# A change to a kernel

A Trainium2 kernel in raw Bass. Each change is traced through the code before it is run; then its result is given, and at the end why.

## The inputs

From the reference program:

~~~python
D_MODEL = 1024
BATCH = 1
SEQ = 256
DEPTH = 1
DEC_BATCH = 1
DEC_SEQ = 256
PAST_LEN = 128
PLE_DIM = 256
EPS = 1e-6
CONV_K = 4
SSD_HEADS = 16
SSD_HEAD_DIM = 64
SSD_INNER = SSD_HEADS * SSD_HEAD_DIM
SSD_GROUPS = 4
SSD_STATE = 128
SSD_XBC = SSD_INNER + 2 * SSD_GROUPS * SSD_STATE
SSD_CHUNK = 128
GDN_HEADS = 8
GDN_HEAD_DIM = 128
GDN_INNER = GDN_HEADS * GDN_HEAD_DIM
GDN_CHUNK = 64
PEER_HEADS = 8
PEER_KEYS = 128
PEER_EXPERTS = PEER_KEYS * PEER_KEYS
PEER_QDIM = 256
PEER_TOPK = 16
PEER_BLOCK = 128
IN_SIZES = (SSD_INNER, SSD_XBC, 2 * SSD_HEADS, 3 * GDN_INNER, GDN_INNER, 2 * GDN_HEADS, 2 * GDN_HEADS, D_MODEL, D_MODEL)
IN_COLS = sum(IN_SIZES)
IN_SPLITS = tuple(int(s) for s in np.cumsum(IN_SIZES)[:-1])
kernel_name = 'hybrid_bissd_bigdn_peer_encoder'
~~~

The reference program's inputs, by name, type and shape:

~~~text
x_prompt: float32 [1, 256, 1024]
x_sample: float32 [1, 256, 1024]
p_prompt: float32 [1, 1, 256, 256]
p_sample: float32 [1, 1, 256, 256]
norm_mix: float32 [1, 1024]
w_in: float32 [1, 1024, 9280]
ssd_conv_w: float32 [1, 4, 2048]
ssd_conv_b: float32 [1, 2048]
ssd_a_log: float32 [1, 2, 16]
ssd_dt_bias: float32 [1, 2, 16]
ssd_d: float32 [1, 16]
ssd_norm: float32 [1, 1024]
w_ssd_out: float32 [1, 1024, 1024]
gdn_conv_w: float32 [1, 4, 3072]
gdn_a_log: float32 [1, 2, 8]
gdn_dt_bias: float32 [1, 2, 8]
gdn_norm: float32 [1, 128]
w_gdn_out: float32 [1, 1024, 1024]
w_out: float32 [1, 1024, 1024]
norm_ffn: float32 [1, 1024]
peer_query: float32 [1, 1024, 2048]
peer_keys: float32 [1, 8, 2, 128, 128]
expert_u: float32 [1, 16384, 1024]
expert_v: float32 [1, 16384, 1024]
norm_ple: float32 [1, 1024]
w_ple_gate: float32 [1, 1024, 1024]
w_ple_proj: float32 [1, 256, 1024]
norm_final: float32 [1024]
~~~

## The kernel

This version passes the check below. Parts that the changes do not touch are left out, as marked.

~~~python
import collections
import numpy as np
import concourse.bass as bass
from concourse import mybir
from concourse.alu_op_type import AluOpType as ALU
ACT = mybir.ActivationFunctionType
AX = mybir.AxisListType
F32 = mybir.dt.float32
F32R = mybir.dt.float32r
U32 = mybir.dt.uint32
P = 128
SEQS = 2
L = 256
T = SEQS * L
TT = T // P
# ... lines 16 to 23 left out
PEER_H, PEER_K, TOPK = 8, 128, 16
NHZ = 2 * PEER_H
HK = PEER_H * TOPK
CW = 512
N_CONV = (SSD_H * SSD_P + 2 * SSD_G * SSD_N + 3 * GDN_H * GDN_D) // P
NEG = -3.0e38
DENSE = 3
TD = DENSE * P
PICK = T // P - DENSE
# ... lines 33 to 45 left out
def squares():
# ... lines 47 to 50 left out
    return np.concatenate([np.broadcast_to(m[k], (P, P)).astype(np.float32) for k in SQUARES], axis=1)
# ... lines 52 to 54 left out
class Steps:
    def __init__(self, eng, sem):
        self.eng, self.sem, self.base, self.k, self.i, self.per = eng, sem, 0, 0, None, 0
# ... lines 58 to 62 left out
    def value(self):
        return self.base + self.k if self.i is None else self.i * self.per + (self.base + self.k)
    def done(self, ins):
        self.k += 1
        ins.then_inc(self.sem, 1)
        self.eng.wait_ge(self.sem, self.value())
# ... lines 69 to 74 left out
    def take(self, name, shape, dt=F32):
        size = 4 * int(np.prod(shape[1:]))
        size += -size % 32
        assert self.at + size <= self.end, (name, self.at + size - self.end)
        t = self.nc.alloc_sbuf_tensor_at(f"{name}_sb", shape, dt, offset=self.at)
        self.at += size
        return t
def bits32(x):
    return x.bitcast(F32)
# ... lines 84 to 93 left out
def build(nc, ins, outs):
# ... lines 95 to 97 left out
    def sem(name):
        m.sems.append(nc.alloc_semaphore(name=name))
        return m.sems[-1]
    def region(start, end):
        return Region(nc, base + int(start * KB), base + int(end * KB))
    m.sem, m.region = sem, region
# ... lines 104 to 111 left out
    m.h_region = lambda: Region(nc, h_at, h_at + 16 * KB)
    rows_at = r.at
    m.nh = r.take("n_high", [P, KT, T], F32R)
    m.nl = r.take("n_low", [P, KT, T], F32R)
# ... lines 116 to 118 left out
    m.ps = nc.alloc_psum_tensor("ps", [P, 8, CW], F32)
    m.gate_pre = nc.dram_tensor("gate_pre", (SIDE, P, T), F32, kind="Internal").ap()
    m.sum_rows = nc.dram_tensor("decay_sum_rows", (2 * SSD_H, T), F32, kind="Internal").ap()
# ... lines 122 to 136 left out
def sq_pair(m, name, mid):
    n = SQUARES.index(name)
    return m.sq[:, n:n + 2, :].unsqueeze(2).broadcast_to([P, 2, mid, P])
# ... lines 140 to 143 left out
class NormT:
# ... lines 145 to 147 left out
        (self.sq_done, self.ms_done, self.root_done, self.vec, self.scaled, self.turned, self.high_done, self.out_done) = (
            m.sem(f"{tag}_{x}") for x in ("squares_done", "mean_done", "root_done", "vector_steps", "scaled_done", "turned",
                                          "high_done", "low_done"))
    def act(self, act, ready=lambda tt: None, between=lambda: None):
        m = self.m
        for tt in range(TT):
            ready(tt)
            act.activation(self.xs[:, tt, :], m.h[:, tt, :], ACT.Square,
# ... lines 156 to 159 left out
        for kt in range(KT):
            act.wait_ge(self.turned, kt + 1)
            act.activation(m.nh[:, kt, :], m.ps[:, kt, :], ACT.Copy,
                           scale=m.colp[:, self.col + kt:self.col + kt + 1]).then_inc(self.high_done, 1)
    def dve(self, dve):
# ... lines 165 to 168 left out
        st.done(dve.reciprocal(m.stat[:, 0, :], m.stat[:, 2, :]))
# ... lines 170 to 172 left out
        for kt in range(KT):
            dve.wait_ge(self.high_done, kt + 1)
            dve.scalar_tensor_tensor(m.nl[:, kt, :], m.ps[:, kt, :], m.colp[:, self.col + kt:self.col + kt + 1],
                                     bits32(m.nh[:, kt, :]), ALU.mult, ALU.subtract).then_inc(self.out_done, 1)
# ... lines 177 to 184 left out
class NormTiles(NormT):
    def act(self, act, ready=lambda tt: None, between=lambda: None):
        m = self.m
        def squares(tt):
            ready(tt)
            act.activation(self.xs[:, tt, :], m.h[:, tt, :], ACT.Square,
# ... lines 191 to 200 left out
        for kt in range(KT):
            act.wait_ge(self.turned, kt + 1)
            act.activation(m.nh[:, kt, :], m.ps[:, kt, :], ACT.Copy,
                           scale=m.colp[:, self.col + kt:self.col + kt + 1]).then_inc(self.high_done, 1)
    def dve(self, dve, ready=lambda: None):
# ... lines 206 to 209 left out
        def scale(tt):
            dve.wait_ge(self.root_done, tt + 1)
            st.done(dve.reciprocal(m.stat[:, 0, tt:tt + 1], m.stat[:, 2, tt:tt + 1]))
# ... lines 213 to 220 left out
        for kt in range(KT):
            dve.wait_ge(self.high_done, kt + 1)
            dve.scalar_tensor_tensor(m.nl[:, kt, :], m.ps[:, kt, :], m.colp[:, self.col + kt:self.col + kt + 1],
                                     bits32(m.nh[:, kt, :]), ALU.mult, ALU.subtract).then_inc(self.out_done, 1)
def mixer_stages(nc, m):
# ... lines 226 to 229 left out
    m.ch = m.region(AT_CH, AT_WORK).take("channels", [P, N_CONV, T])
    r = m.region(AT_END - 4.25, AT_END)
    m.small = r.take("small", [P, TT, 64])
    m.decay = r.take("decay", [P, TT, 48])
# ... lines 234 to 244 left out
def project_stage(nc, m):
    m.vt = m.ch[:, CH_X:CH_X + 8, :].rearrange("p (t a) n -> p t (a n)", t=TT)
    m.kt = m.ch[:, CH_V:CH_V + 8, :].rearrange("p (t a) n -> p t (a n)", t=TT)
    norm = NormTiles(nc, m, m.region(AT_CH, AT_WORK), "mix_norm", COL_MIX)
    x_in = [m.sem(f"tokens{tt}_loaded") for tt in range(TT)]
# ... lines 250 to 256 stand in the diff
    FIRST = (CH_K, CH_Q)
    NORMS_AT = [c + NH + LAG for c in FIRST]
    SPREAD_AT = [t + 3 for t in NORMS_AT]
    DECAYS_AT = NORMS_AT[0] + 1
    ROWS_AT = DECAYS_AT + 2
# ... lines 262 to 277 stand in the diff
    part_in = [m.sem(f"w_first{h}_loaded") for h in range(2)]
    part_high, part_low = m.sem("w_first_high_done"), m.sem("w_first_low_done")
    ws_in, small_high, small_low = m.sem("w_small_loaded"), m.sem("w_small_high"), m.sem("w_small_low")
    high, low = m.sem("w_high_done"), m.sem("w_low_done")
    prod, taps0, conv, active = m.sem("channels_product"), m.sem("centre_tap"), m.sem("other_taps"), m.sem("channels_active")
    dve_s, gate_steps, act_small, dve_small = (m.sem(x) for x in ("conv_dve_steps", "small_dve_steps", "small_act", "small_dve"))
    exped, gate_out = m.sem("small_exps"), m.sem("gdn_decay_products")
    small_prod, small_out = m.sem("small_product"), m.sem("small_copied")
    small_staged, small_turned = m.sem("small_staged"), m.sem("small_turned")
# ... lines 287 to 292 stand in the diff
    par = m.colp[:, COL_CONV:COL_MIX].rearrange("p (c k) -> p c k", k=5)
    HALF = KT // 2
    def laid(t):
        return t if t < CH_K else t + 16 if t < CH_V else t + 16 if t < CH_Q else t - 8 if t < CH_B else t - 24
    def tap(t, k):
        return par[:, laid(t), k:k + 1]
# ... lines 299 to 305 left out
    def turn(g):
        n, r = divmod(g, 8)
        half, tt = divmod(r, TT)
        return (CH_X, CH_V, CH_K)[n], (m.xt, m.vt, m.kt)[n], half, tt
    def head_of(t):
        for n, c in enumerate(FIRST):
            if c <= t < c + NH:
                return n * NH + t - c
        return None
    def spreads_behind(t):
        if SPREAD_AT[0] <= t < SPREAD_AT[0] + NH:
            return [t - SPREAD_AT[0]]
        k = 2 * (t - SPREAD_AT[1])
        return [NH + n for n in (k, k + 1) if 0 <= n < NH] if t < N_CONV else [NH + n for n in range(max(k, 0), NH)]
    def spread_bank(n):
        return 5 if n < NH else 4 + n % 2
    with nc.Block() as block:
        @block.sync
        def _(sp):
# ... lines 325 to 341 left out
            sp.dma_start(m.rowp[:, :], m.ins["row_params"].broadcast_to([P, ROWS])).then_inc(const_in, 16)
# ... lines 343 to 347 left out
                load(c)
                if c == 14:
                    sp.wait_ge(rows_copied, 1)
                    sp.dma_start(m.sum_rows, sum_rows[:, :]).then_inc(rows_stored, 16)
            sp.wait_ge(rows_stored, 16)
# ... lines 353 to 361 stand in the diff
                pool.tensor_tensor(wl[:, 0, ks, :], w[:, 0, ks, :], bits32(wh[:, 0, ks, :]), ALU.subtract).then_inc(part_low, 1)
            pool.wait_ge(small_high, 1)
            pool.tensor_tensor(wsl[:, :, :], ws[:, :, :], bits32(wsh[:, :, :]), ALU.subtract).then_inc(small_low, 1)
            for c in range(1, CHUNKS):
                pool.wait_ge(high, c)
                pool.tensor_tensor(wl[:, c % 2, :, :], w[:, c % 2, :, :], bits32(wh[:, c % 2, :, :]), ALU.subtract).then_inc(low, 1)
                if c == 4:
                    pool.wait_ge(eye_in, 16)
                    pool.tensor_copy(rows[:, :, :], sq(m, "eye")[:, 0:NH].unsqueeze(2).broadcast_to([P, NH, P])).then_inc(made, 1)
        @block.tensor
        def _(pe):
            def tile_product(t, ready=lambda k: None):
# ... lines 374 to 377 left out
                if t >= BANKS:
                    pe.wait_ge(conv, t - BANKS + 1)
                products(pe, m.ps[:, t % BANKS, :], [(wh[:, j, k, f], wl[:, j, k, f]) for k in range(KT)],
# ... lines 381 to 385 left out
            def spreads(t):
                for n in spreads_behind(t):
                    if n == 0:
                        pe.wait_ge(made, 2)
                        pe.wait_ge(act_small, 1)
                    if n % NH == 0:
                        pe.wait_ge(split_l, n // NH + 1)
                    if n >= 1:
                        pe.wait_ge(scaled, n if n <= NH else n - 1)
                    for last, part in enumerate((norms_h, norms_l)):
                        ins = pe.matmul(m.ps[:, spread_bank(n), :], rows[:, n % NH, :], part[:, :], start=last == 0, stop=last == 1)
# ... lines 397 to 399 left out
            for t in range(N_CONV):
# ... lines 401 to 408 left out
                        last = pe.transpose(m.ps[:, 7, tt * 64:(tt + 1) * 64], small_t[:, tt * P:(tt + 1) * P], sq(m, "eye")[0:64, 0:64])
                    last.then_inc(small_turned, 1)
                k = head_of(t - LAG)
                if k is not None:
                    if k == 0:
# ... lines 414 to 423 stand in the diff
                    g = m.decay[:, :, :].rearrange("p t (a n) -> p t a n", n=16)
                    for n, mask in enumerate(("le", "ge", "gt", "lt")):
                        part = g[:, :, 1:3, :] if n % 2 else g[:, :, 0:3:2, :]
                        last = pe.matmul(m.ps[:, 5, n * P:(n + 1) * P].rearrange("p (t a n) -> p t a n", a=2, n=16), sq(m, mask), part,
                                         start=True, stop=True)
# ... lines 429 to 436 left out
                for g in turns_behind(t):
                    base, _, half, tt = turn(g)
                    if base == CH_K:
                        pe.wait_ge(scaled, 4 * half + 4)
                    else:
                        pe.wait_ge(active, base + 4 * half + 4)
# ... lines 443 to 446 left out
                    for a in range(4):
                        last = pe.transpose(m.ps[:, 6 + g % 2, a * P:(a + 1) * P],
                                            m.ch[:, base + half * 4 + a, tt * P:(tt + 1) * P], sq(m, "eye"))
# ... lines 450 to 452 left out
        def _(act):
            def split(c):
                act.wait_ge(w_in[c % 2], 16 * (c // 2 + c % 2))
                act.activation(wh[:, c % 2, :, :], w[:, c % 2, :, :], ACT.Copy).then_inc(high, 1)
            def first_weights():
                for h in range(2):
                    ks = slice(h * HALF, (h + 1) * HALF)
                    act.wait_ge(part_in[h], 16)
                    act.activation(wh[:, 0, ks, :], w[:, 0, ks, :], ACT.Copy).then_inc(part_high, 1)
                act.wait_ge(col_in, 16)
            def silu(t):
                ct = m.ch[:, t, :]
                act.wait_ge(conv, t + 1)
                act.activation(ct, ct, ACT.Silu).then_inc(active, 1)
# ... lines 467 to 475 stand in the diff
                        _, out, half, tt = turn(g)
                        act.wait_ge(turned, g + 1)
                        act.activation(out[:, tt, half * CW:(half + 1) * CW], m.ps[:, 6, :], ACT.Copy).then_inc(copied[0], 1)
            norm.act(act, lambda tt: act.wait_ge(x_in[tt], 16), first_weights)
            split(1)
            act.wait_ge(ws_in, 16)
            act.activation(wsh[:, :, :], ws[:, :, :], ACT.Copy).then_inc(small_high, 1)
            for t in range(N_CONV):
                if t:
                    copies(t - 1)
                if t == 2:
                    act.wait_ge(small_prod, 1)
                    act.activation(small_t[:, :], m.ps[0:64, 6, :], ACT.Copy).then_inc(small_staged, 1)
                if t == 3:
                    act.wait_ge(small_turned, 1)
                    act.activation(m.small[:, :, :], m.ps[:, 7, 0:TT * 64].rearrange("p (t n) -> p t n", n=64),
                                   ACT.Copy).then_inc(small_out, 1)
                act.wait_ge(prod, t + 1)
                act.activation(m.ch[:, t, :], m.ps[:, t % BANKS, :], ACT.Identity, bias=tap(t, 4), scale=tap(t, 2)).then_inc(taps0, 1)
# ... lines 495 to 498 left out
                if t == 3:
                    act.wait_ge(const_in, 32)
                    act.activation(tab[:, :], m.rowp[:, ROW_ALOG:ROW_ALOG + 48], ACT.Exp).then_inc(exped, 1)
                    act.wait_ge(gate_steps, 3)
                    act.activation(tmp[:, 2, :, :], tmp[:, 1, :, :], ACT.Exp).then_inc(exped, 1)
                    act.wait_ge(small_out, 1)
                    act.activation(m.small[:, :, 48:64], m.small[:, :, 48:64], ACT.Sigmoid)
                for n in range(2):
                    if t == NORMS_AT[n]:
                        act.wait_ge(summed, (n + 1) * NH)
                        act.activation(norms[:, :], m.ps[:, 4, :], ACT.Sqrt, bias=m.eps[:, 0:1]).then_inc(rooted, 1)
                    if t == NORMS_AT[n] + 1:
                        act.wait_ge(inverted, n + 1)
                        act.activation(norms_h[:, :], norms[:, :], ACT.Copy).then_inc(split_h, 1)
                if t == DECAYS_AT + 1:
                    act.wait_ge(gate_out, 1)
                    sums = m.ps[:, 5, :].rearrange("p (n t a c) -> p n t a c", n=4, t=TT, a=2)
                    for n in range(2):
                        act.activation(m.sums[:, :, n * SSD_H:(n + 1) * SSD_H], sums[:, n, :, 0, :], ACT.Copy)
# ... lines 518 to 521 left out
                if t == ROWS_AT:
                    act.wait_ge(rows_turned, 1)
                    act.activation(sum_rows[:, :], m.ps[0:2 * SSD_H, 6, :], ACT.Copy).then_inc(rows_copied, 1)
# ... lines 525 to 527 left out
        def _(dve):
            st, sm = Steps(dve, dve_s), Steps(dve, gate_steps)
            bias = m.rowp[:, ROW_BIAS:ROW_BIAS + 48].unsqueeze(1).broadcast_to([P, TT, 48])
            z, nz, e, s, q = (tmp[:, n, :, :] for n in range(5))
            def gates_first():
                dve.wait_ge(small_out, 1)
                dve.wait_ge(const_in, 32)
# ... lines 535 to 556 stand in the diff
                        _, out, half, tt = turn(g)
                        dve.wait_ge(turned, g + 1)
                        dve.tensor_copy(out[:, tt, half * CW:(half + 1) * CW], m.ps[:, 7, :]).then_inc(copied[1], 1)
            def scale(n):
                dve.wait_ge(spread, n + 1)
                c = m.ch[:, FIRST[n // NH] + n % NH, :]
                dve.scalar_tensor_tensor(c, c, 1.0 if n < NH else GDN_D ** -0.5, m.ps[:, spread_bank(n), :],
                                         ALU.mult, ALU.mult).then_inc(scaled, 1)
            norm.dve(dve, lambda: dve.wait_ge(col_in, 16))
# ... lines 566 to 573 stand in the diff
                        dve.reciprocal(norms[:, :], norms[:, :]).then_inc(inverted, 1)
                    if t == NORMS_AT[n] + 2:
                        dve.wait_ge(split_h, n + 1)
                        dve.tensor_tensor(norms_l[:, :], norms[:, :], bits32(norms_h[:, :]), ALU.subtract).then_inc(split_l, 1)
                if t == DECAYS_AT + 2:
                    dve.wait_ge(act_small, 1)
                    dve.tensor_scalar(m.ned[:, :, :, :], m.edk[:, 0:2, :, :], -1.0, None, ALU.mult)
                    for c in range(TS):
                        w = m.reach[:, c:TT:TS, :]
                        dve.tensor_tensor(w, w, m.small[:, c:TT:TS, c * SSD_H:(c + 1) * SSD_H], ALU.mult)
                if t == ROWS_AT + 2:
                    dve.wait_ge(rows_turned, 1)
                    forward, backward = m.sums[:, :, 0:SSD_H], m.sums[:, :, SSD_H:2 * SSD_H]
                    st.done(dve.tensor_tensor(backward, backward, forward, ALU.subtract))
                    dve.tensor_scalar(forward, forward, -1.0, None, ALU.mult)
                if t:
                    copies(t - 1)
                    for n in spreads_behind(t - 1):
# ... lines 592 to 597 stand in the diff
                    xx = x[:, :, 0:L - lo] if lo else x[:, :, hi:L]
                    op = dve.scalar_tensor_tensor(yy, xx, tap(t, k), yy, ALU.mult, ALU.add)
                    if n < 2:
                        st.done(op)
                    else:
# ... lines 603 to 607 left out
class SideGates:
    PER = 2
    TRIPS = 4
    def __init__(self, m, tag, first, second=None):
        self.m, self.first, self.two = m, first, second is not None
        r = m.h_region()
        self.w = r.take(f"{tag}_gate_w", [P, KT, P])
        slots = [[x.take(f"{tag}_gate_{part}{n}", [P, KT, P], F32R) for part in ("high", "low")] for n, x in enumerate((r, second)) if x]
        self.wh, self.wl = ([slots[b % len(slots)][part] for b in range(self.PER)] for part in range(2))
        self.out = r.take(f"{tag}_gate_out", [P, T])
        self.loaded, self.high_done, self.low_done, self.filled, self.copied, self.stored = (
            m.sem(f"{tag}_gate_{x}") for x in ("loaded", "high_done", "low_done", "product", "copied", "stored"))
    def sp(self, sp, beside=lambda q: None):
        n = self.PER * self.TRIPS
        sp.sem_inc(self.stored, 16)
        def load(q):
            chunk, f = divmod(self.first + q, 4)
            a, half = divmod(chunk, 2)
            src = self.m.ins["w_gates"][4 * a + 2 + half].rearrange("p (k n) -> p k n", n=CW)[:, :, f * P:(f + 1) * P]
            sp.dma_start(self.w[:, :, :], src).then_inc(self.loaded, 16)
        load(0)
        for q in range(n):
# ... lines 630 to 634 left out
            beside(q)
        sp.wait_ge(self.stored, 16 * (n + 1))
    def high(self, act, i, b):
# ... lines 638 to 640 left out
        elif i or b:
            act.wait_ge(self.filled, i * self.PER + b)
        act.activation(self.wh[b][:, :, :], self.w[:, :, :], ACT.Copy).then_inc(self.high_done, 1)
    def low(self, dve, i, b):
        dve.wait_ge(self.high_done, i * self.PER + (b + 1))
        dve.tensor_tensor(self.wl[b][:, :, :], self.w[:, :, :], bits32(self.wh[b][:, :, :]), ALU.subtract).then_inc(self.low_done, 1)
    def copy(self, act, i, b):
        hold(act, self.m, self.filled, i * self.PER + (b + 2))
        hold(act, self.m, self.stored, i * (16 * self.PER) + 16 * (b + 1))
        act.activation(self.out[:, :], self.m.ps[:, 7, :], ACT.Copy).then_inc(self.copied, 1)
    def pe(self, pe, i, b, first, last):
# ... lines 652 to 655 left out
        for n in range(first, last):
            k, part = divmod(n, 3)
            ins = pe.matmul(m.ps[:, 7, :], (self.wl if part == 2 else self.wh)[b][:, k, :], (m.nl if part == 1 else m.nh)[:, k, :],
# ... lines 659 to 661 left out
def ssd_stage(nc, m):
# ... lines 663 to 685 left out
    with nc.Block() as block:
        @block.sync
        def _(sp):
            rows = m.sum_rows.rearrange("(d h) t -> d h t", d=2)
            def load(g, s):
                for d in range(2):
                    src = rows[d, heads(g), s * L:(s + 1) * L].unsqueeze(0).broadcast_to([P, SSD_R, L])
                    sp.dma_start(sum_rows[s][:, d, :, :], src).then_inc(rows_in[s], 16)
            def beside(q):
# ... lines 695 to 700 left out
            side.sp(sp, beside)
        @block.scalar
        def _(act):
            def turned(g, s):
# ... lines 705 to 707 left out
                act.activation(bt[s][:, :, :], turns, ACT.Copy).then_inc(b_copied[s], 1)
            def backward(g, s):
# ... lines 710 to 712 left out
                for t in range(TS):
                    for h in range(SSD_R):
                        col = SSD_H + g * SSD_R + h
                        last = act.activation(mix[s][:, t, h, :], sc[s][:, 1, t, :], ACT.Copy, scale=m.small[:, TS * s + t, col:col + 1])
# ... lines 717 to 724 left out
            def states(g, s):
# ... lines 726 to 728 left out
                act.activation(state[s][:, :, :], far(s), ACT.Copy).then_inc(state_copied[s], 1)
# ... lines 730 to 745 left out
        def _(pool):
            def tokens(g, s):
# ... lines 748 to 750 left out
                reach = m.reach[:, TS * s:TS * s + TS, heads(g)].unsqueeze(3).broadcast_to([P, TS, SSD_R, SSD_P])
                pool.tensor_tensor(by_head(xw[s][:, :, :]), x, reach, ALU.mult).then_inc(x_done[s], 1)
                skip = m.rowp[:, ROW_D + g * SSD_R:ROW_D + (g + 1) * SSD_R].unsqueeze(1).unsqueeze(3)
                if g:
                    pool.wait_ge(out_done[s], g)
                pool.tensor_tensor(by_head(xd[s][:, :, :]), x, skip.broadcast_to([P, TS, SSD_R, SSD_P]), ALU.mult).then_inc(skip_done[s], 1)
# ... lines 757 to 818 left out
        def _(dve):
            st = Steps(dve, dve_s)
            def masks(g, s):
                dve.wait_ge(scored[s], g + 1)
                for d in range(2):
                    last = dve.tensor_tensor(sc[s][:, d, :, :], scores(s), sq(m, "ge" if d else "le").unsqueeze(1).broadcast_to([P, TS, P]),
                                             ALU.mult)
                last.then_inc(masked[s], 1)
            def limits(g, s):
                dve.wait_ge(rows_in[s], 32 * (g + 1))
                for t in range(TS):
                    for h in range(SSD_R):
                        col = SSD_H + g * SSD_R + h
                        forward, backward = (sum_rows[s][:, d, h, t * P:(t + 1) * P] for d in range(2))
                        last = dve.scalar_tensor_tensor(e[s][:, t, h, :], backward, m.sums[:, TS * s + t, col:col + 1], forward,
                                                        ALU.subtract, ALU.min)
# ... lines 835 to 865 left out
def gdn_stage(nc, m):
# ... lines 867 to 886 left out
    (staged, kq_done, stepped, summed, decayed, weighed, eye_laid, inv_done, turned, first_done, second_done, y_done, y_copied,
     masked, qk_copied, p_done, split_done, u_done, vn_done, kd_done, s_done, s_copied, ks_done, z_done, w_done, o_done, out_done) = (
        sems(x) for x in ("staged", "kq", "steps_made", "summed", "decayed", "weighed", "eye_laid",
# ... lines 890 to 909 left out
    with nc.Block() as block:
        @block.sync
        def _(sp):
            sp.dma_start(halves[:, :, :], m.ins["halves"].rearrange("p (n c) -> p n c", c=P)).then_inc(halves_in, 16)
            sp.wait_ge(nought_made, 1)
            def clear(q):
                sp.dma_start(m.g_dense[q * CLEAR:(q + 1) * CLEAR].rearrange("j i t -> i j t"),
                             nought[:, :].unsqueeze(1).broadcast_to([P, CLEAR, TD])).then_inc(cleared, 16)
            def beside(q):
# ... lines 919 to 930 left out
        def _(act):
            act.sem_inc(side.copied, 1)
            with act.Fori(0, TRIPS) as i:
# ... lines 934 to 941 left out
                for u in U:
                    act.wait_ge(summed[u], i + 2)
                    act.activation(e[u][:, :, :], whole4(u), ACT.Exp).then_inc(decayed[u], 1)
                for u in U:
                    act.wait_ge(kq_done[u], i + 1)
                    kk = whole(u).rearrange("p (c a n) -> p c a n", c=2, a=2)
                    act.activation(both(vn[u]), kk[:, :, 1, :], ACT.Copy).then_inc(qk_copied[u], 1)
                    hold(act, m, out_done[u], i + 1)
                    act.activation(invs[u][:, :, :], pair(sq(m, "eye")), ACT.Copy).then_inc(eye_laid[u], 1)
# ... lines 951 to 957 left out
                for lv in range(NL):
                    for u in U:
                        act.wait_ge(y_done[u], i * NL + (lv + 1))
                        act.activation(y[u], whole4(u)[:, 2:4, :], ACT.Copy).then_inc(y_copied[u], 1)
# ... lines 962 to 973 left out
                for u in U:
                    act.wait_ge(s_done[u], i + 1)
                    act.activation(st8[u], both(whole4(u)), ACT.Copy).then_inc(s_copied[u], 1)
# ... lines 977 to 982 left out
            for k in range(KT // 2):
                act.wait_ge(piece_in[k], 16)
                act.activation(m.first_high[:, k, :], m.first_w[:, k, :], ACT.Copy).then_inc(piece_high, 1)
# ... lines 986 to 1075 left out
        def _(pe):
            for u in U:
                pe.sem_inc(summed[u], 1)
                pe.sem_inc(ks_done[u], 1)
            pe.sem_inc(side.filled, 1)
            with pe.Fori(0, TRIPS) as i:
                for u in U:
# ... lines 1083 to 1087 left out
                    last.then_inc(summed[u], 1)
# ... lines 1089 to 1163 left out
class Stream:
# ... lines 1165 to 1171 left out
    def sp(self, sp, others=lambda n: None):
        for n in range(2 * len(self.chunks)):
            others(n)
            j, half = n % 2, KT // 2 * CW
# ... lines 1176 to 1181 left out
    def high(self, act, n):
# ... lines 1183 to 1188 left out
        act.activation(self.wh[:, j, :, :], self.w[:, j, :, :], ACT.Copy).then_inc(self.high_done, 1)
    def low(self, eng, n):
        j = n % 2
        eng.wait_ge(self.high_done, n + 1 - self.ready)
        eng.tensor_tensor(self.wl[:, j, :, :], self.w[:, j, :, :], bits32(self.wh[:, j, :, :]),
                          ALU.subtract).then_inc(self.low_done, 1)
# ... lines 1195 to 1230 left out
def merge_programs(m):
# ... lines 1232 to 1250 left out
    (silu, gated, squared, reduced, meaned, rooted, dve_s, scaled, turned, t_high, t_out, sig, mixed, m_high, m_low, added) = (
        m.sem(f"merge_{x}") for x in ("silu", "z_multiplied", "squared", "reduced", "meaned", "rooted", "dve_steps", "scaled",
# ... lines 1253 to 1301 left out
    def scalar(act):
        def squares(a, first):
            for tt in range(TT):
# ... lines 1305 to 1307 left out
                act.activation(sqs[:, tt % 2, :], y[a][:, tt, :], ACT.Square).then_inc(squared, 1)
# ... lines 1309 to 1329 left out
        for a in range(2):
            for kt in range(KT):
                act.wait_ge(turned, KT * a + kt + 1)
                col = COL_GDNN if a else COL_SSDN + kt
                act.activation(yh[:, kt, :], m.ps[:, kt, :], ACT.Copy, scale=m.colp[:, col:col + 1]).then_inc(t_high, 1)
            for n in range(2):
                stream.act(act, FIRST[a] + n, lambda: sigmoids(2 * a + n))
                if a:
                    for f in range(4):
                        act.wait_ge(mixed, 8 + 4 * n + f + 1)
                        act.activation(mh[:, 4 * n + f, :], mT[:, 4 * n + f, :], ACT.Copy).then_inc(m_high, 1)
        stream.act(act, OUT, lambda: None)
    def vector(dve):
        st = Steps(dve, dve_s)
        def reduce(a, first):
            for tt in range(TT):
                dve.wait_ge(squared, first + tt + 1)
# ... lines 1347 to 1373 left out
        for a in range(2):
            for kt in range(KT):
                dve.wait_ge(t_high, KT * a + kt + 1)
                col = COL_GDNN if a else COL_SSDN + kt
                dve.scalar_tensor_tensor(yl[:, kt, :], m.ps[:, kt, :], m.colp[:, col:col + 1], bits32(yh[:, kt, :]),
                                         ALU.mult, ALU.subtract).then_inc(t_out, 1)
            if a == 0:
                scale(1)
            for n in range(2):
# ... lines 1383 to 1391 left out
                if a:
                    for f in range(4):
                        dve.wait_ge(m_high, 4 * n + f + 1)
                        dve.tensor_tensor(ml[:, 4 * n + f, :], mT[:, 4 * n + f, :], bits32(mh[:, 4 * n + f, :]),
                                          ALU.subtract).then_inc(m_low, 1)
# ... lines 1397 to 1410 left out
class FfnNorm(NormT):
# ... lines 1412 to 1423 left out
    def dve(self, dve, merge):
# ... lines 1425 to 1444 left out
        for kt in range(KT):
            dve.wait_ge(self.high_done, kt + 1)
            dve.scalar_tensor_tensor(m.nl[:, kt, :], m.ps[:, kt, :], m.colp[:, self.col + kt:self.col + kt + 1],
                                     bits32(m.nh[:, kt, :]), ALU.mult, ALU.subtract).then_inc(self.out_done, 1)
# ... lines 1449 to 1452 left out
        for half in range(2):
# ... lines 1454 to 1464 left out
class Query:
# ... lines 1466 to 1512 left out
    def act(self, act, split):
# ... lines 1514 to 1517 left out
        def copies(p):
            for f in range(4):
                g = 4 * p + f
                act.wait_ge(self.stream.prod, g + 1)
                act.activation(self.qT[:, g, :], self.m.ps[:, g % 8, :], ACT.Copy).then_inc(self.q_out, 1)
# ... lines 1523 to 1526 left out
        for g in range(4, 4 * TT):
            act.wait_ge(self.scored, g + 1)
            act.activation(self.scores_of(g), self.m.ps[:, g % 8, :], ACT.Copy).then_inc(self.out_act, 1)
# ... lines 1530 to 1537 left out
def up_stage(nc, m, g_dense, a_dense, down, opening, merge):
# ... lines 1539 to 1555 left out
    take = lambda name, shape, dt=F32: r.take(f"up_{name}", shape, dt)
# ... lines 1557 to 1560 left out
    best, pos, part = take("best", [P, PEER_H, TOPK]), take("pos", [P, PEER_H, TOPK], U32), take("part", [P, HK], U32)
# ... lines 1562 to 1564 left out
    summed = take("gates_summed", [P, DENSE, HK])
    sem = lambda name: m.sem(f"up_{name}")
    dve_s, exped, placed, maxed = (sem(x) for x in ("dve_steps", "gate_exp", "gates_placed", "best_less_max"))
# ... lines 1568 to 1573 left out
    gates_of = lambda tt, h0, h1: (gates[:, tt, h0 * TOPK:h1 * TOPK] if tt < DENSE else m.v_gate[:, tt - DENSE, h0 * TOPK:h1 * TOPK])
    exp_at = []
    query = Query(nc, m, merge)
    def vector(dve):
# ... lines 1578 to 1580 left out
        def low_part():
            j, n = split[0], split[0] % RING
            dve.wait_ge(high, j + 1)
            dve.tensor_tensor(ul[:, n, :, :], u[:, n, :, :], bits32(uh[:, n, :, :]), ALU.subtract).then_inc(low, 1)
# ... lines 1585 to 1608 left out
        for c, (tt, h0, h1) in enumerate(ORDER):
# ... lines 1610 to 1630 left out
            dve.tensor_tensor(gate, best[:, h0:h1, :], top1, ALU.subtract).then_inc(maxed, 1)
# ... lines 1632 to 1646 left out
            dve.wait_ge(exped, c + 1)
# ... lines 1648 to 1721 left out
    def gpsimd(pool):
        def scatter(tt, h):
# ... lines 1724 to 1726 left out
            for k in range(h * TOPK, (h + 1) * TOPK):
                at = bass.IndirectOffsetOnAxis(ap=place[:, tt, k:k + 1], axis=0)
                pool.indirect_dma_start(cells, at, summed[:, tt, k:k + 1], None).then_inc(stored[tt], 16)
# ... lines 1730 to 1739 left out
    def scalar(act):
        act.sem_inc(gelu, RING)
        def split(j):
            n = j % RING
            act.wait_ge(u_in[n], 16 * (j // RING + 1))
            act.activation(uh[:, n, :, :], u[:, n, :, :], ACT.Copy).then_inc(high, 1)
        query.act(act, split)
        for j in range(PEER_K):
            for c in range(len(ORDER)):
                if j == max(exp_at[c] - RING, 0):
                    gate = gates_of(*ORDER[c])
                    act.wait_ge(maxed, c + 1)
                    act.activation(gate, gate, ACT.Exp).then_inc(exped, 1)
# ... lines 1753 to 1776 left out
class FirstBlock:
# ... lines 1778 to 1784 left out
    def value_high(self, act, j):
        act.activation(self.vh[:, j, :], self.v[:, j, :], ACT.Copy).then_inc(self.v_high, 1)
    def weight_high(self, act, j):
        act.wait_ge(self.weighed, j + 1)
        act.activation(self.wh[:, j, :], self.a[:, j, :], ACT.Copy).then_inc(self.w_high, 1)
    def value_low(self, dve, j):
        dve.wait_ge(self.v_high, j + 1)
        dve.tensor_tensor(self.vl[:, j, :], self.v[:, j, :], bits32(self.vh[:, j, :]), ALU.subtract).then_inc(self.v_low, 1)
# ... lines 1793 to 1797 left out
    def weight_lows(self, dve):
        for j in range(DOWN_J):
            dve.wait_ge(self.w_high, j + 1)
            dve.tensor_tensor(self.wl[:, j, :], self.a[:, j, :], bits32(self.wh[:, j, :]), ALU.subtract).then_inc(self.w_low, 1)
# ... lines 1802 to 1816 left out
def down_stage(nc, m, down, g_dense, a_dense):
# ... lines 1818 to 1820 left out
    BANKS = 2 * DENSE
    r = m.region(AT_SCORES + KB_SELECTED, AT_END - KB_DOWN)
    take = lambda name, shape, dt=F32: r.take(f"down_{name}", shape, dt)
# ... lines 1824 to 1843 left out
    sem = lambda name: m.sem(f"down_{name}")
# ... lines 1845 to 1851 left out
    prod, weighed, w_high, w_low, v_high, v_low, picked_w, taken, zeroed = (
        sem(x) for x in ("products", "weighed", "w_high_done", "w_low_done", "v_high_done", "v_low_done",
                         "picked_weights_done", "rows_taken", "odd_zeroed"))
# ... lines 1855 to 1866 left out
    with nc.Block() as block:
        @block.sync
        def _(sp):
# ... lines 1870 to 1883 left out
            sp.dma_start(pT[:, :, :], m.ins["p_t"].rearrange("p (k t) -> p k t", t=T)).then_inc(p_in, 16)
# ... lines 1885 to 1889 left out
            sp.dma_start(gain[:, :], m.gain_row.broadcast_to([P, D])).then_inc(gain_in, 16)
            sp.dma_start(gain_out[:, :], m.ins["norm_final"].broadcast_to([P, D])).then_inc(gain_in, 16)
# ... lines 1892 to 1898 left out
        def _(pool):
# ... lines 1900 to 1918 left out
            pool.memset(odd[:, :, :], 0.0).then_inc(zeroed, 1)
# ... lines 1920 to 1928 left out
        def _(dve):
# ... lines 1930 to 1936 left out
            def split(i, b):
                n = i * 2 + b
                for j in range(JB):
                    dve.wait_ge(v_high, n * JB + (j + 1))
                    dve.tensor_tensor(vl[b][:, j, :], v[:, b, j, :], bits32(vh[b][:, j, :]), ALU.subtract).then_inc(v_low, 1)
                    dve.wait_ge(w_high, n * JB + (j + 1))
                    dve.tensor_tensor(wl[b][:, j, :], a[:, b, j, :], bits32(wh[b][:, j, :]), ALU.subtract).then_inc(w_low, 1)
# ... lines 1944 to 1962 left out
            dve.wait_ge(zeroed, 1)
# ... lines 1964 to 1988 left out
            def weights_low(n):
                for k in range(PIECES):
                    dve.wait_ge(high, n * PIECES + k + 1)
                    ks = slice(k * PIECE, (k + 1) * PIECE)
                    dve.tensor_tensor(pwl[n][:, ks, :], pw[n][:, ks, :], bits32(pwh[n][:, ks, :]), ALU.subtract).then_inc(low, 1)
            def normed_low(x):
                t = slice(TILE_ORDER[x] * P, (TILE_ORDER[x] + 1) * P)
                for b in range(2):
                    dve.wait_ge(n_high, 2 * x + b + 1)
                    dve.tensor_tensor(m.nl[:, 4 * b:4 * b + 4, t], turn_bank(x, b), bits32(m.nh[:, 4 * b:4 * b + 4, t]),
                                      ALU.subtract).then_inc(n_low, 1)
            def gated(g, c=slice(0, CW), part=0):
                n, x = divmod(g, TT)
                dve.wait_ge(gate, g + part + 1)
# ... lines 2003 to 2006 left out
            def final_mean(x):
                dve.wait_ge(squared, TT + x + 1)
# ... lines 2009 to 2047 left out
            dve.wait_ge(squared, LAST_GATE + 1)
# ... lines 2049 to 2060 left out
        def _(act):
# ... lines 2062 to 2064 left out
            for j in range(JB):
                act.activation(vh[1][:, j, :], v[:, 1, j, :], ACT.Copy).then_inc(v_high, 1)
                act.wait_ge(weighed, JB + j + 1)
                act.activation(wh[1][:, j, :], a[:, 1, j, :], ACT.Copy).then_inc(w_high, 1)
            with act.Fori(1, NB // 2) as i:
                for b in range(2):
                    act.wait_ge(v_in[b], i * 16 + 16)
                    act.wait_ge(prod, i * 2 + (b + 1))
                    for j in range(JB):
                        act.activation(vh[b][:, j, :], v[:, b, j, :], ACT.Copy).then_inc(v_high, 1)
                        act.wait_ge(weighed, i * (2 * JB) + (b * JB + j + 1))
                        act.activation(wh[b][:, j, :], a[:, b, j, :], ACT.Copy).then_inc(w_high, 1)
            def weights_high(n):
                act.wait_ge(w_in[n], 16)
                for k in range(0, KT, PIECE):
                    act.activation(pwh[n][:, k:k + PIECE, :], pw[n][:, k:k + PIECE, :], ACT.Copy).then_inc(high, 1)
            def stats(x):
                act.wait_ge(whole, x + 1)
                act.activation(xs[:, x % 2, :], m.h[:, TILE_ORDER[x], :], ACT.Square, accum_out=m.stat[:, 0, x:x + 1]).then_inc(sq_done, 1)
                act.wait_ge(ms_done, x + 1)
                act.activation(m.stat[:, 2, x:x + 1], m.stat[:, 1, x:x + 1], ACT.Sqrt).then_inc(root_done, 1)
            def normed_high(x):
                act.wait_ge(turned, x + 1)
                t = slice(TILE_ORDER[x] * P, (TILE_ORDER[x] + 1) * P)
                for b in range(2):
                    act.activation(m.nh[:, 4 * b:4 * b + 4, t], turn_bank(x, b), ACT.Copy).then_inc(n_high, 1)
            def gate_of(g, c=slice(0, CW), part=0):
                act.wait_ge(gates, g + part + 1)
                if g >= TT:
                    act.wait_ge(added, g - TT + 1)
                act.activation(sg[:, g % TT, c], m.ps[:, gate_bank(0 if part else g % TT), c], ACT.Sigmoid).then_inc(gate, 1)
            def squares(g, c=slice(0, CW)):
                n, x = divmod(g, TT)
                act.wait_ge(added, g + 1)
                act.activation(pw[0][:, g, c], m.h[:, TILE_ORDER[x], n * CW + c.start:n * CW + c.stop], ACT.Square,
                               accum_out=fin[:, n, x:x + 1]).then_inc(squared, 1)
# ... lines 2101 to 2110 left out
            act.wait_ge(bank_done, BANKS)
# ... lines 2112 to 2134 left out
        def _(pe):
# ... lines 2136 to 2138 left out
            def tile(q):
                tt, half = divmod(q, 2)
# ... lines 2141 to 2215 left out
def layouts(**a):
# ... lines 2217 to 2222 left out
    part = lambda n: w[:, at[n]:at[n + 1]]
    conv_w = np.concatenate([part(1), part(3)], axis=1)
    gates = np.concatenate([part(0), part(7), part(4), part(8)], axis=1)
    small = np.concatenate([part(2), part(5), part(6)], axis=1)
# ... lines 2227 to 2264 left out
~~~

## The check

Each version is built for the chip and then run in the instruction-level simulator with its race detector on. The run must end, and the outputs must be finite and agree with the reference within bounds. A version can fail by a data race, a semaphore race, a deadlock, NaN or inf, wrong values, a read of memory that it has not written, or a refusal by the build. The simulator fills memory that was never written with NaN and refuses most reads of bytes that still belong to an earlier tile.

## Change 1, to the kernel above

~~~diff
--- before.py
+++ after.py
@@ -250,7 +250,8 @@
     eye_in, col_in, const_in = m.sem("eye_loaded"), m.sem("columns_loaded"), m.sem("constants_loaded")
     CC = 2 * P
     CHUNKS = N_CONV // 2
-    BANKS = 4
+    BANKS = 3
+    SQUARE_BANK = 3
     NH = GDN_H
     SQUARED = 2
     LAG = 2
@@ -262,16 +263,17 @@
     ROWS_TURN = 8
     small_r, w_r, split_r = m.region(AT_XT, AT_OG), m.region(AT_OG, AT_CH), m.region(AT_WORK, AT_END - 4.25)
     w = w_r.take("w_slots", [P, 2, KT, CC])
-    tmp = small_r.take("small_tmp", [P, 5, TT, 48])
     ws = small_r.take("w_small", [P, KT, 64])
     wsh, wsl = small_r.take("w_small_high", [P, KT, 64], F32R), small_r.take("w_small_low", [P, KT, 64], F32R)
-    tab = small_r.take("a_coefficients", [P, 48])
     small_t = small_r.take("small_t", [64, T])
-    s2 = split_r.take("squares_of", [P, SQUARED, T])
+    s2_low = split_r.take("squares_low", [P, SQUARED, T], F32R)
+    beside = m.h_region()
+    s2_high = beside.take("squares_high", [P, SQUARED, T], F32R)
+    tmp, tab = beside.take("small_tmp", [P, 5, TT, 48]), beside.take("a_coefficients", [P, 48])
     wh, wl = split_r.take("w_high", [P, 2, KT, CC], F32R), split_r.take("w_low", [P, 2, KT, CC], F32R)
     norms = split_r.take("norms_of", [P, T])
     norms_h, norms_l = (split_r.take(f"norms_{x}", [P, T], F32R) for x in ("high", "low"))
-    strip = split_r.take("column_strip", [P, NH - 1 + P])
+    strip = split_r.take("column_strip", [P, NH - 1 + P + 25], F32R)
     rows = split_r.take("row_selectors", [P, NH, P], F32R)
     sum_rows = split_r.take("sum_rows", [2 * SSD_H, T])
     w_in = [m.sem(f"w_slot{j}_loaded") for j in range(2)]
@@ -287,6 +289,7 @@
     squared, summed, rooted, inverted, spread, scaled = (
         m.sem(x) for x in ("qk_squared", "qk_summed", "qk_rooted", "qk_inverted", "qk_spread", "qk_scaled"))
     split_h, split_l = m.sem("norms_high_done"), m.sem("norms_low_done")
+    squared_h, squared_l = m.sem("qk_squares_high"), m.sem("qk_squares_low")
     made, zeroed = m.sem("selectors_made"), m.sem("strip_zeroed")
     rows_turned, rows_copied, rows_stored = (m.sem(f"sum_rows_{x}") for x in ("turned", "copied", "stored"))
     turned, copied = m.sem("turned"), [m.sem(f"turned_copied_{x}") for x in ("act", "dve")]
@@ -353,9 +356,9 @@
         @block.gpsimd
         def _(pool):
             pool.memset(m.eps[:, :], EPS)
-            pool.memset(strip[:, :], 0.0).then_inc(zeroed, 1)
+            pool.memset(bits32(strip[:, :]), 0.0).then_inc(zeroed, 1)
             pool.wait_ge(zeroed, 1)
-            pool.memset(strip[:, NH - 1:NH], 1.0).then_inc(made, 1)
+            pool.memset(bits32(strip[:, NH - 1:NH]), 1.0).then_inc(made, 1)
             for h in range(2):
                 ks = slice(h * HALF, (h + 1) * HALF)
                 pool.wait_ge(part_high, h + 1)
@@ -414,10 +417,11 @@
                         pe.wait_ge(made, 1)
                     if k == NH:
                         pe.wait_ge(rooted, 1)
-                    pe.wait_ge(squared, k + 1)
+                    pe.wait_ge(squared_l, k + 1)
                     j = k % NH
-                    pe.matmul(m.ps[:, 4, :], strip[:, NH - 1 - j:NH - 1 - j + P], s2[:, k % SQUARED, :], start=j == 0,
-                              stop=j == NH - 1).then_inc(summed, 1)
+                    column = strip[:, NH - 1 - j:NH - 1 - j + P]
+                    pe.matmul(m.ps[:, 4, :], column, s2_high[:, k % SQUARED, :], start=j == 0, stop=False)
+                    pe.matmul(m.ps[:, 4, :], column, s2_low[:, k % SQUARED, :], start=False, stop=j == NH - 1).then_inc(summed, 1)
                 if t == DECAYS_AT:
                     pe.wait_ge(const_in, 32)
                     pe.wait_ge(dve_small, 1)
@@ -467,9 +471,13 @@
                 k = head_of(t)
                 if k is not None:
                     act.wait_ge(active, t + 1)
+                    if k:
+                        act.wait_ge(squared_l, k)
+                    act.activation(m.ps[:, SQUARE_BANK, :], ct, ACT.Square).then_inc(squared, 1)
+                    act.wait_ge(squared, k + 1)
                     if k >= SQUARED:
                         act.wait_ge(summed, k - SQUARED + 1)
-                    act.activation(s2[:, k % SQUARED, :], ct, ACT.Square).then_inc(squared, 1)
+                    act.activation(s2_high[:, k % SQUARED, :], m.ps[:, SQUARE_BANK, :], ACT.Copy).then_inc(squared_h, 1)
             def copies(t):
                 for g in turns_behind(t):
                     if g % 2 == 0:
@@ -535,22 +543,26 @@
                 sm.done(dve.tensor_tensor(z, m.small[:, :, 0:48], bias, ALU.add))
                 sm.done(dve.tensor_scalar(nz, z, -1.0, None, ALU.mult))
                 sm.done(dve.tensor_tensor(nz, nz, z, ALU.min))
-            def gates_second():
-                dve.wait_ge(exped, 2)
-                sm.done(dve.tensor_scalar(nz, e, 2.0, None, ALU.add))
-                sm.done(dve.reciprocal(nz, nz))
-                sm.done(dve.tensor_tensor(s, e, nz, ALU.mult))
-                sm.done(dve.tensor_tensor(e, s, s, ALU.mult))
+            def gates_of(part):
                 co = log1p_coeffs()
-                sm.done(dve.tensor_scalar(q, e, co[-1], None, ALU.mult))
-                for c in co[-2:0:-1]:
-                    sm.done(dve.scalar_tensor_tensor(q, q, c, e, ALU.add, ALU.mult))
-                sm.done(dve.scalar_tensor_tensor(q, q, co[0], s, ALU.add, ALU.mult))
-                sm.done(dve.tensor_scalar(z, z, 0.0, None, ALU.max))
-                sm.done(dve.scalar_tensor_tensor(m.small[:, :, 0:48], q, 2.0, z, ALU.mult, ALU.add))
-                sm.done(dve.tensor_scalar(tab[:, :], tab[:, :], -1.0, None, ALU.mult))
-                dve.tensor_tensor(m.decay[:, :, :], m.small[:, :, 0:48], tab[:, :].unsqueeze(1).broadcast_to([P, TT, 48]),
-                                  ALU.mult).then_inc(dve_small, 1)
+                if part == 0:
+                    dve.wait_ge(exped, 2)
+                    sm.done(dve.tensor_scalar(nz, e, 2.0, None, ALU.add))
+                    sm.done(dve.reciprocal(nz, nz))
+                    sm.done(dve.tensor_tensor(s, e, nz, ALU.mult))
+                    sm.done(dve.tensor_tensor(e, s, s, ALU.mult))
+                    sm.done(dve.tensor_scalar(q, e, co[-1], None, ALU.mult))
+                elif part < 3:
+                    half = len(co) // 2 - 1
+                    for c in co[-2:0:-1][half * (part - 1):half * part]:
+                        sm.done(dve.scalar_tensor_tensor(q, q, c, e, ALU.add, ALU.mult))
+                else:
+                    sm.done(dve.scalar_tensor_tensor(q, q, co[0], s, ALU.add, ALU.mult))
+                    sm.done(dve.tensor_scalar(z, z, 0.0, None, ALU.max))
+                    sm.done(dve.scalar_tensor_tensor(m.small[:, :, 0:48], q, 2.0, z, ALU.mult, ALU.add))
+                    sm.done(dve.tensor_scalar(tab[:, :], tab[:, :], -1.0, None, ALU.mult))
+                    dve.tensor_tensor(m.decay[:, :, :], m.small[:, :, 0:48], tab[:, :].unsqueeze(1).broadcast_to([P, TT, 48]),
+                                      ALU.mult).then_inc(dve_small, 1)
             def copies(t):
                 for g in turns_behind(t):
                     if g % 2 == 1:
@@ -566,8 +578,8 @@
             for t in range(N_CONV):
                 if t == 3:
                     gates_first()
-                if t == 4:
-                    gates_second()
+                if 4 <= t < 8:
+                    gates_of(t - 4)
                 for n in range(2):
                     if t == NORMS_AT[n] + 1:
                         dve.wait_ge(rooted, n + 1)
@@ -592,6 +604,11 @@
                         scale(n)
                 y = m.ch[:, t, :].rearrange("p (s l) -> p s l", l=L)
                 x = m.ps[:, t % BANKS, :].rearrange("p (s l) -> p s l", l=L)
+                k = head_of(t - LAG)
+                if k is not None:
+                    dve.wait_ge(squared_h, k + 1)
+                    j = k % SQUARED
+                    dve.tensor_tensor(s2_low[:, j, :], m.ps[:, SQUARE_BANK, :], bits32(s2_high[:, j, :]), ALU.subtract).then_inc(squared_l, 1)
                 dve.wait_ge(taps0, t + 1)
                 for n, (k, lo, hi) in enumerate(((0, 2, 0), (1, 1, 0), (3, 0, 1))):
                     yy = y[:, :, lo:L - hi]
~~~

### Trace

1. Hunks in order.
- `BANKS` 4 to 3, new `SQUARE_BANK = 3`.
- `s2` becomes `s2_low` (F32R, `split_r`) and `s2_high` (F32R, `m.h_region()`). `tmp` and `tab` move to `m.h_region()`. `strip` becomes F32R, 135 to 160 columns.
- New semaphores `squared_h`, `squared_l`.
- `strip` memsets go through `bits32`.
- PE: two matmuls per head into bank 4, behind `squared_l`.
- ACT: Square to bank 3, then Copy to `s2_high`.
- DVE: the gates are cut into four parts at t = 4..7, and `s2_low` is made before the taps.

2. Channel numbers. `N_CONV` = (1024 + 1024 + 3072)/128 = 40. The branches of `laid` (t, +16, +16, -8, -24), over the order x, B/C, q, k, v, give CH_K = 8, CH_V = 16, CH_Q = 24, CH_B = 32. Heads 0..7 are tiles 8..15 and heads 8..15 are tiles 24..31. `NORMS_AT` = [18, 34], `SPREAD_AT` = [21, 37], `DECAYS_AT` = 19.

3. Three product banks. PE writes bank t % 3 after `pe.wait_ge(conv, t - BANKS + 1)`. At t = 3 that is conv >= 1 for bank 0, at t = 20 conv >= 18 (tile 17, bank 2), at t = 39 conv >= 37 (tile 36, bank 0). ACT and DVE index the bank with the same `t % BANKS`. The DVE taps wait for `taps0`, so conv covers both readers.

4. Does anything else touch bank 3? Printed users in this stage are banks 0..2 (products), 4 (sums), 5 (decays, spreads), 4 and 5 (later spreads), 6 and 7 (small part, turns). The norm read all eight banks, but Square first writes bank 3 for tile 8, behind products that consumed every `nh` and `nl`. Each step on bank 3 has a guard: the ACT write, then `act.wait_ge(squared, k + 1)`, the ACT read, `squared_h`, the DVE read, `squared_l`, then the next ACT write behind `act.wait_ge(squared_l, k)`. For k = 8 the value 8 covers head 7. ACT and DVE never meet there.

5. Reuse of the square slots. `s2_high[k % 2]` is rewritten after `summed >= k - 1`. For k = 2 that is 1, meaning head 0's second matmul. `summed` hangs on the low matmul, and the Trainium skill's TensorE page says matmuls complete in program order, so the high matmul is finished too. DVE rewrites `s2_low[k % 2]` only after `squared_h >= k + 1`, which ACT raised after that same wait. Both slots are ordered through k = 15.

6. Can the three engines wait in a ring? The place where ACT calls `silu` is in left-out lines, so lags 0, 1 and 2 are each tried.
- DVE trip t needs `squared_h` of tile t-2. ACT makes it in trip t-2, t-1 or t. At lag 2, ACT trip t needs product t, which needs conv of tile t-3.
- ACT's Square of tile u needs `squared_l` of tile u-1, from DVE trip u+1, and that stands before the taps of u+1. At lag 0, ACT issues `taps0` of u, then silu after conv of u; its Copy needs `summed` from PE trip u, which needs DVE trip u's `s2_low`, and that stands ahead of DVE's taps of u. The next head's Square waits for DVE trip u+2, whose `s2_low` needs tile u's `squared_h`, already given.
- DVE trip t first runs `copies(t - 1)` and the scales, which need PE trip t-1. That needs `squared_l` of tile t-3 from DVE trip t-1.
Every edge leads backwards at each lag, for t = 8, 10, 15 and 24.

7. Norm trip: ACT at t = 18 waits `summed >= 8`. Head 7 is tile 15, handled in PE trip 17 and DVE trip 17. DVE waits `rooted` only at 19. The second group's start at k = 8 waits `rooted >= 1`, so bank 4 has been read out.

8. Accumulation in bank 4. The high matmul has `start=j == 0`, the low has `start=False`, `stop=j == NH - 1`. One start per group of sixteen matmuls. Spreads enter bank 4 only for n >= 8, from trip 37 on, after the read at 34. The column selectors are 0 and 1, and high plus low restores the square; the sum stays close to fp32.

9. Does `h_region` still hold live data? It starts as `m.h`, the tokens read by the norm. `tab` and `tmp` are first written at t = 3, behind `const_in`/`small_out`, and `s2_high` at tile 8. All follow products of the finished norm. `SideGates` overlays this same region in the next stage, so the tokens are not kept beyond this one. Use is 4096 + 3840 + 192 = 8128 bytes of 16384. Reads of `tmp` and `tab` end with the DVE gates at t = 7, inside the block.

10. Gates. Part 0 waits `exped >= 2`; every step goes through `sm.done`, so each read after write has its wait. `dve_small` rises at trip 7, and PE needs it at 19. ACT's `gate_steps >= 3` is met by `gates_first`. The polynomial: `co[-2:0:-1]` has len - 2 entries, and parts 1 and 2 take 2 * (len // 2 - 1). An even length takes all, an odd one would drop `co[1]` and give wrong decays. `log1p_coeffs` is left out, so this stays open.

11. `strip`. The largest slice ends at 7 + 128 = 135, below 160, and all 160 columns are memset. The one-column memset waits for `zeroed`, and PE waits `made >= 1`. The bytes are fp32 0.0 and 1.0, exact in any rounding. Whether the builder accepts an F32R operand whose producer wrote it as F32, or one starting at an odd element, the Trainium skill does not say; element alignment to 4 bytes holds for each j. This is a remaining build risk.

12. Space. `split_r` holds 4096 + 32768 + 2048 + 4096 + 640 + 4096 + 2048 = 49792 bytes, 96 more than before (544 to 640 for `strip`). Its bounds are left out, so no total can be compared; the growth is small. `small_r` shrinks.

13. Operands. ACT writes fp32 to PSUM and reads it back; the DVE subtract has one PSUM input and one SBUF input; Pool touches SBUF only. `scale` writes `m.ch` in place after `spread`, which follows `rooted`, so Square's read of the channel is long done. All legal.

14. Weighing. No certain fault appears on the printed lines. The riskiest new access is the shared bank 3, closed by `act.wait_ge(squared_l, k)` and `dve.wait_ge(squared_h, k + 1)`. Remaining doubts are the parity of the coefficients and the builder's view of the F32R `strip`. The forecast is a pass.

Verdict before the run: it passes the check (chance of passing: 77 in 100).

### Result

The version passed the check. It also gave the right result on a Trainium2 chip.

## Why change 1 passed

A near version failed with a data race:

~~~text
RaceCondition: Single-core race (core 0)
WRITE(ssd_tokens_sb_59) without proper synchronization with prior op READ(small_tmp_sb_74) which is DVE instruction #54, but this WRITE is only synchronized with DVE instructions through #50.
[cut]
~~~

From that version to this one:

~~~diff
--- before.py
+++ after.py
@@ -264,11 +264,11 @@
     small_r, w_r, split_r = m.region(AT_XT, AT_OG), m.region(AT_OG, AT_CH), m.region(AT_WORK, AT_END - 4.25)
     w = w_r.take("w_slots", [P, 2, KT, CC])
-    tmp = small_r.take("small_tmp", [P, 5, TT, 48])
     ws = small_r.take("w_small", [P, KT, 64])
     wsh, wsl = small_r.take("w_small_high", [P, KT, 64], F32R), small_r.take("w_small_low", [P, KT, 64], F32R)
-    tab = small_r.take("a_coefficients", [P, 48])
     small_t = small_r.take("small_t", [64, T])
     s2_low = split_r.take("squares_low", [P, SQUARED, T], F32R)
-    s2_high = m.h_region().take("squares_high", [P, SQUARED, T], F32R)
+    beside = m.h_region()
+    s2_high = beside.take("squares_high", [P, SQUARED, T], F32R)
+    tmp, tab = beside.take("small_tmp", [P, 5, TT, 48]), beside.take("a_coefficients", [P, 48])
     wh, wl = split_r.take("w_high", [P, 2, KT, CC], F32R), split_r.take("w_low", [P, 2, KT, CC], F32R)
     norms = split_r.take("norms_of", [P, T])
~~~

The change spreads the second part of the gate arithmetic, `gates_second`, which used to run whole at `t == 4`, over `4 <= t < 8` through `gates_of(t - 4)`. `tmp` and `tab` are therefore read until trip 7. In the near version both still came from `small_r`, which starts at `AT_XT`.

The message names a WRITE of `ssd_tokens` against a READ of `small_tmp` by DVE #54, with the writer ordered only through DVE #50. `ssd_tokens` is likely `m.xt`. Its first turns wait for `active` at `base + 4 * half + 4`, that is 4 tiles for `CH_X`, so its copies can come due while later gate parts still run. The likely writer is ACT's `copies`, since even turns go there; the message does not name it.

Before the change, every gate read preceded the taps of tile 4 on DVE, which likely put the reads behind a `conv` value the token copies already waited for; `turns_behind` is not printed.

The line that keeps this version right is `tmp, tab = beside.take("small_tmp", [P, 5, TT, 48]), beside.take("a_coefficients", [P, 48])`. It puts both in the token area, which the norm has finished with, next to `s2_high` and not over it: 4096 + 3840 + 192 = 8128 of 16384 bytes. The rule, that a write needs an ordering with every earlier read of its bytes, comes from the message.

The trace in hindsight. The forecast was right, but the trace missed the main risk. Step 9 decided the relevant part: it cleared the new home of `tmp` and `tab` and placed their last reads at trip 7. It never asked why they left `small_r`, and step 12 noted only that `small_r` shrinks. Step 14 named bank 3 as the riskiest access instead.

Step 10 is false in "every step goes through `sm.done`": the closing product into `m.decay` ends in `.then_inc(dve_small, 1)`. Its inputs are still waited for.

The pass settles the builder's acceptance of the F32R `strip` and the fit of `split_r`; it makes an even coefficient count likely. Step 6 tried lags because the place of `silu` is left out, and step 10 guessed at `log1p_coeffs`.

To carry over. When work on scratch is spread over later loop trips, find which later tensor shares the scratch's bytes and check that its first write is ordered after the new last read, not the old one.
